# A change to a kernel

A Trainium2 kernel in raw Bass. Each change is traced through the code before it is run; then its result is given, and at the end why.

## The inputs

From the reference program:

~~~python
D_MODEL = 1024
BATCH = 1
SEQ = 128
DEPTH = 2
DEC_BATCH = 1
DEC_SEQ = 512
PAST_LEN = 128
GRID_W = 64
CHUNK = 128
N_MIXERS = 2
N_A = (DEPTH + 1) // 2
N_B = DEPTH // 2
A_HEADS = 4
A_DV = D_MODEL // A_HEADS
A_DK = A_DV // 2
A_IN = 2 * A_HEADS * A_DK + 2 * A_HEADS * A_DV + 4 * A_HEADS
A_FBIAS_LO = 3.0
A_FBIAS_HI = 6.0
B_HEADS = 8
B_DK = D_MODEL // B_HEADS
B_DV = 2 * D_MODEL // B_HEADS
B_IN = 2 * B_HEADS * B_DK + 2 * B_HEADS * B_DV
B_DECAY_BASE = 5.0
ROPE_BASE = 10000.0
D_FF = ((8 * D_MODEL // 3 + 127) // 128) * 128
CONV_W = 3
EPS = 1e-6
kernel_name = 'hybrid_mlstm_retention_diffusion_step'
F32 = jnp.float32
_drawn_inputs = setup_inputs
def setup_inputs(seed: int = 0) -> dict:
    key = jax.random.key(seed)
    ks = jax.random.split(key, 32)
    nrm = lambda k, shape, s: jax.random.normal(k, shape, F32) * s
    f_bias = jnp.linspace(A_FBIAS_LO, A_FBIAS_HI, A_HEADS, dtype=F32)
    b_gate = nrm(ks[10], (N_A, 4, A_HEADS), 0.1)
    b_gate = b_gate.at[:, 1].add(f_bias).at[:, 3].add(f_bias)
    decay = B_DECAY_BASE + jnp.arange(B_HEADS, dtype=F32) + nrm(ks[14], (N_B, 2, B_HEADS), 0.1)
    return {
        'x_prompt': nrm(ks[0], (BATCH, SEQ, D_MODEL), 1.0),
        'x_sample': nrm(ks[1], (DEC_BATCH, DEC_SEQ, D_MODEL), 1.0),
        'state_mlstm_C': nrm(ks[2], (DEC_BATCH, N_A, 2, A_HEADS, A_DK, A_DV), 0.5),
        'state_mlstm_n': nrm(ks[3], (DEC_BATCH, N_A, 2, A_HEADS, A_DK), 0.5),
        'state_mlstm_m': nrm(ks[4], (DEC_BATCH, N_A, 2, A_HEADS), 1.0),
        'state_ret_S': nrm(ks[5], (DEC_BATCH, N_B, 2, B_HEADS, B_DK, B_DV), 1.0),
        'c': nrm(ks[6], (DEC_BATCH, D_MODEL), 1.0),
        'c_ctx': nrm(ks[7], (D_MODEL,), 1.0),
        'norm_gain': 1.0 + nrm(ks[8], (DEPTH, 4, D_MODEL), 0.02),
        'ada_w': nrm(ks[9], (DEPTH, D_MODEL, 6 * D_MODEL), 0.5 * D_MODEL ** -0.5),
        'ada_b': nrm(ks[11], (DEPTH, 6 * D_MODEL), 0.1),
        'ml_w_in': nrm(ks[12], (N_A, D_MODEL, A_IN), D_MODEL ** -0.5),
        'ml_b_gate': b_gate,
        'ml_norm': 1.0 + nrm(ks[13], (N_A, A_HEADS, A_DV), 0.02),
        'ml_w_out': nrm(ks[15], (N_A, A_HEADS * A_DV, D_MODEL), (A_HEADS * A_DV) ** -0.5),
        'ret_w_in': nrm(ks[16], (N_B, D_MODEL, B_IN), D_MODEL ** -0.5),
        'ret_decay': decay,
        'ret_norm': 1.0 + nrm(ks[17], (N_B, B_HEADS, B_DV), 0.02),
        'ret_w_out': nrm(ks[18], (N_B, B_HEADS * B_DV, D_MODEL), (B_HEADS * B_DV) ** -0.5),
        'ffn_w_up': nrm(ks[19], (DEPTH, D_MODEL, 2 * D_FF), D_MODEL ** -0.5),
        'ffn_conv': nrm(ks[20], (DEPTH, CONV_W, 2 * D_FF), 0.5),
        'ffn_conv_b': nrm(ks[21], (DEPTH, 2 * D_FF), 0.02),
        'ffn_w_down': nrm(ks[22], (DEPTH, D_FF, D_MODEL), D_FF ** -0.5),
    }
def setup_inputs(seed=0):
    import zlib
    import numpy as np
    out = dict(_drawn_inputs(seed))
    spreads = {}
    factors = {'ml_norm': 7.803, 'ret_norm': 8.0, 'ffn_conv_b': 4.188}
    for name, (base, spread) in spreads.items():
        noise = np.random.default_rng([zlib.crc32(name.encode()), seed]).standard_normal(out[name].shape)
        drawn = base * np.exp(spread * noise) if base else spread * noise
        out[name] = __import__('jax').numpy.asarray(drawn.astype(out[name].dtype))
    for name, factor in factors.items():
        out[name] = (out[name] * factor).astype(out[name].dtype)
    return out
~~~

## The kernel

This version passes the check below. Parts that the changes do not touch are left out, as marked.

~~~python
from contextlib import ExitStack, contextmanager
import math
import numpy as np
import concourse.bass as bass
from concourse import mybir
F32 = mybir.dt.float32
F32R = mybir.dt.float32r
ACT = mybir.ActivationFunctionType
ALU = mybir.AluOpType
ds = bass.ds
P = 128
D_MODEL = 1024
KT = D_MODEL // P
PROMPT = 128
SAMPLE = 512
TOK = PROMPT + SAMPLE
HALF = TOK // 2
CH = TOK // P
# ... lines 19 to 21 left out
FT = D_FF // P
HALVES = (FT // 2 - 1, FT // 2 + 1)
A_HEADS, B_HEADS = 4, 8
DK, DV = 128, 256
EPS = 1e-6
SLOTS = 4
UNIT = 2048
# ... lines 29 to 40 left out
        self.n, self.turn, self.per = 0, None, 0
    def now(self, back=0):
        n = self.n - back
        return n if self.turn is None else self.turn * self.per + n
    def add(self, k=1):
        self.n += k
        return self.now()
# ... lines 48 to 58 left out
        tally.turn = None
def hybrid_step(nc, x_prompt, x_sample, st_C, st_n, st_m, st_S, c_lat, c_ctx, norm_gain, ada_w, ada_b,
# ... lines 61 to 63 left out
    with ExitStack() as ctx:
        def sb(name, shape, stack=ctx, dt=F32):
            return stack.enter_context(nc.sbuf_tensor(name, shape, dt))
# ... lines 67 to 81 left out
        sq_y = sq[:, 0, :].rearrange("p (n t) -> p n t", n=2)
# ... lines 83 to 90 left out
        ident, mean_w, ones = common[:, 0:P], common[:, P:2 * P], common[:, 2 * P:3 * P]
        h_both = sb("h_both", [P, 2 * KT, TOK], dt=F32R)
        u_high, u_low = h_both[:, 0:KT, :], h_both[:, KT:2 * KT, :]
        w_high = [sb(f"w_high{s}", [P, UNIT], dt=F32R) for s in range(2)]
        ring, ring_low = [], []
# ... lines 96 to 104 left out
            hT = sb("hT", [P, 2 * B_HEADS, TOK], place)
        hT_low = sb("hT_low", [P, 2 * B_HEADS, TOK], mixer, F32R)
        h_units = hT[:, :, :].rearrange("p a t -> p (a t)").rearrange("p (n m) -> p n m", m=UNIT)
# ... lines 108 to 145 left out
        zcol = sb("zcol", [P, 2, B_HEADS], ret_mem)
        cdcol = sb("cdcol", [P, 2, B_HEADS], ret_mem)
        XI = sb("XI", [P, 2, B_HEADS, P], ret_mem)
# ... lines 149 to 159 stand in the diff
        for s in range(2, SLOTS):
            sb(f"ring_hole{s}", [P, UNIT], io_mem)
        rows = sb("rows", [P, 5, P], io_mem)
        xin = sb("xin", [P, CH, D_MODEL], io_mem)
        io_mem.close()
        krt = hT[:, 0, :]
        early = hT[:, 1:8, :].rearrange("p a t -> p (a t)")[:, 0:2 * UNIT].rearrange("p (s m) -> p s m", s=2)
        PJ = ctx.enter_context(nc.psum_tensor("PJ", [P, 2, 2, 512], F32))
        AT = ctx.enter_context(nc.psum_tensor("AT", [P, 4, 512], F32))
# ... lines 169 to 171 left out
        mean_half = [AT[:, 2 + b, 0:HALF] for b in range(2)]
# ... lines 173 to 175 left out
        ring_full = [sem(f"ring_full{s}") for s in range(SLOTS)]
        made = [sem(f"made{s}") for s in range(SLOTS)]
# ... lines 178 to 181 left out
        early_full, early_made = [sem("early_full0"), sem("early_full1")], [sem("early_made0"), sem("early_made1")]
        gates_in = sem("gates_in")
        h_split, l_split = [sem("h_split0"), sem("h_split1")], [sem("l_split0"), sem("l_split1")]
# ... lines 185 to 189 left out
        sqy_ready, sqy_added = sem("sqy_ready"), sem("sqy_added")
        sqx_ready, sqx_added, sqx_used = sem("sqx_ready"), sem("sqx_added"), sem("sqx_used")
        std_ready, sum_zero, stat_full = sem("std_ready"), sem("sum_zero"), sem("stat_full")
# ... lines 193 to 199 left out
        o_full, o_free, var_ready, hstd_ready = sem("o_full"), sem("o_free"), sem("var_ready"), sem("hstd_ready")
# ... lines 201 to 213 left out
        w_out = [ml_w_out, ret_w_out]
        OUT0_FULL = 2
        OUT0_HALF = KT - OUT0_FULL
        OUT0_HIGH = (None, h_units_high[:, 4, :], h_units_high[:, 3, :], h_units_high[:, 2, :])
        DOWN_HALF = 2 * KT
        EVACS_BEFORE_ML = 3
# ... lines 220 to 235 stand in the diff
            return KT + 2 * KT * gap + KT * b + k + 1
        FFN = (("up", HALVES[0] // 2, 0), ("down", KT // 2, 0), ("up", HALVES[1] // 2, HALVES[0]),
               ("down", KT // 2, HALVES[0]))
# ... lines 239 to 244 left out
        def _(sp):
            uses = [Tally() for _ in range(SLOTS)]
            def load(slot, src, k, width, outputs):
                if uses[slot].turn is not None or uses[slot].n > 0:
                    sp.wait_ge(made[slot], uses[slot].now())
                dst = ring[slot][:, 0:k * width].rearrange("p (k m) -> p k m", k=k)
                sp.dma_start(dst, src.rearrange("(k p) m -> p k m", p=P)).then_inc(ring_full[slot], 16)
                uses[slot].add(outputs)
            def per(*outputs):
                return {f"s{s}": (uses[s], n) for s, n in enumerate(outputs)}
            splits = [Tally(), Tally()]
# ... lines 256 to 268 left out
            def ada_unit(part, k):
                layer, first = PARTS[part]
                return ada_w[layer, k * P:(k + 1) * P, first * P:first * P + UNIT]
            def load_ada(part, k, slot):
                if uses[slot].n > 0:
                    sp.wait_ge(made[slot], uses[slot].now())
                sp.dma_start(ring[slot][:, :], ada_unit(part, k)).then_inc(ring_full[slot], 16)
                uses[slot].add()
            def load_early(n):
                if n >= 2:
                    sp.wait_ge(early_made[n % 2], n // 2)
                sp.dma_start(early[:, n % 2, :], ada_unit(P_EARLY[n // KT], n % KT)).then_inc(early_full[n % 2], 16)
# ... lines 281 to 286 stand in the diff
            sp.dma_start(rows[:, 2, :], cr[0:P, :]).then_inc(rows_in, 16)
            sp.dma_start(rows[:, 3, :], cr[P:2 * P, :]).then_inc(rows_in, 16)
            sp.dma_start(rows[0:8, 4, :], cr[2 * P:264, :]).then_inc(rows_in, 16)
            sp.dma_start(rows[8:96, 4, :], ffn_conv_b.rearrange("l (t m) -> (l t) m", m=P)).then_inc(rows_in, 16)
            sp.dma_start(xin[:, 0, :], x_prompt[0]).then_inc(x_in[0], 16)
            for c in range(1, CH):
                sp.dma_start(xin[:, c, :], x_sample[0, (c - 1) * P:c * P, :]).then_inc(x_in[c], 16)
            for k in range(KT):
                load_ada(P_START, k, k % SLOTS)
            for layer in range(DEPTH):
# ... lines 297 to 309 left out
                if layer == 0:
# ... lines 311 to 337 left out
                    for k, place in enumerate(GAP_FROM):
                        if place == "hT":
# ... lines 340 to 346 stand in the diff
                        sp.wait_ge(l_split[s], splits[s].now())
                        sp.dma_start(ring[s][:, 0:KT * 256].rearrange("p (k m) -> p k m", k=KT),
                                     w[0, :, s * hk:s * hk + 256].rearrange("(k p) m -> p k m", p=P)).then_inc(ring_full[s], 16)
                        uses[s].add(2)
                    sp.wait_ge(made[1], ffn_done)
                    with loop(sp, GROUPS[layer] - 1, **per(4, 4, CH, CH)) as g:
                        load_v(g)
                        load_gates(g)
# ... lines 355 to 365 stand in the diff
                up, down = ffn_w_up[layer], ffn_w_down[layer]
                for kind, turns, first in FFN:
                    start = kind == "up" and first == 0
                    for again in range(2 if kind == "down" and first > 0 else 1):
                        with loop(sp, turns - start, sp0=(splits[0], 1), sp1=(splits[1], 1)) as i:
                            for s in range(2):
                                sp.wait_ge(l_split[s], splits[s].add())
# ... lines 373 to 498 left out
        def _(a):
# ... lines 500 to 530 left out
            def step_of_half(gap, i):
                if i == 0:
                    half_std(0)
                if gap < 3:
                    for k in ADD_AT[gap][i]:
                        square_x(gap, 0, k)
                    if i == STD_AT[gap]:
                        half_std(0)
                    for n in range(SPLIT_AT[gap][i], SPLIT_AT[gap][i + 1]):
                        if n == 0 or (n % 2 == 1 and n < 2 * KT - 1):
                            high_half(gap, 0, (n + 1) // 2)
            def second_half(gap, weights):
                half_std(1)
                if gap < 3:
                    weights()
# ... lines 546 to 566 stand in the diff
                a.activation(w_high[s % 2][:, :], ring[s][:, :], ACT.Copy).then_inc(h_split[s % 2], 1)
            def high_to(s):
                a.wait_ge(ring_full[s], landed[s].add() * 16)
                a.activation(OUT0_HIGH[s], ring[s][:, :], ACT.Copy).then_inc(h_split[s % 2], 1)
            def ada_row_out(part):
                if part in P_EARLY:
                    a.wait_ge(early_made[1], KT // 2 * part)
                elif part == P_OUT:
                    a.wait_ge(early_made[1], KT // 2 * part)
                elif part == P_GAP:
                    for s in (2, 3):
                        outs[s].add()
# ... lines 579 to 588 stand in the diff
            def scaling_start(after):
# ... lines 590 to 595 left out
            def pj(slot):
                a.wait_ge(made[slot], outs[slot].add())
                pjn.add()
                free[(pjn.n - 1) % 2].add()
                return (pjn.n - 1) % 2
# ... lines 601 to 643 left out
            for layer in range(DEPTH):
# ... lines 645 to 790 left out
                if layer == 0:
# ... lines 792 to 795 left out
                    for m in range(OUT0_FULL):
# ... lines 797 to 799 left out
                        a.activation(uT[:, m, :].rearrange("p (b t) -> p b t", b=2), PJ[:, s, :, 0:HALF], ACT.Copy
# ... lines 801 to 803 left out
                    for t in range(2 * OUT0_HALF):
                        b, m = t // OUT0_HALF, OUT0_FULL + t % OUT0_HALF
# ... lines 806 to 836 stand in the diff
                        a.activation(conv[:, b, :].rearrange("p (b t) -> p b t", b=2), PJ[:, s, :, 0:HALF],
                                     ACT.Identity, scale=cols[:, ds(t + (COL_CONV + (layer * 3 + 1) * 2 * FT + b * FT), 1)],
                                     bias=cols[:, ds(t + (COL_CONVB + layer * 2 * FT + b * FT), 1)]).then_inc(conv_begun, 1)
                        if b == 0:
                            a.wait_ge(pj_free[s], free[s].now())
# ... lines 842 to 854 left out
                for kind, turns, first in FFN:
# ... lines 856 to 862 left out
                    elif first == 0:
                        with loop(a, turns, **tallies) as i:
                            for j in range(2):
                                down_tile(j)
                                high_weights(j)
                    else:
                        gap = 2 * layer + 1
# ... lines 870 to 881 stand in the diff
            for n, (c, half) in enumerate(OUT_ORDER):
# ... lines 883 to 885 left out
                a.activation(xin[:, c, half * 4 * P:(half + 1) * 4 * P], out_bank[n], ACT.Copy).then_inc(out_by_scalar, 1)
        @block.vector
        def _(v):
            own, pjn, stn = Tally(), Tally(), Tally()
            free, cvn, gen, hd = [Tally(), Tally()], Tally(), Tally(), Tally()
            turnn = Tally()
            outs = [Tally() for _ in range(SLOTS)]
# ... lines 893 to 895 left out
            def pj(slot):
                v.wait_ge(made[slot], outs[slot].add())
                pjn.add()
                return (pjn.n - 1) % 2
# ... lines 900 to 946 left out
            def step_of_half(gap, i):
                if i == 0:
                    half_rstd(0)
                add_y(gap, 0, ADD_AT[gap][i])
                if gap < 3:
                    if i == STD_AT[gap]:
                        half_rstd(0)
                    split_half(gap, 0, SPLIT_AT[gap][i], SPLIT_AT[gap][i + 1])
            def second_half(gap, between):
                half_rstd(1)
                add_y(gap, 1, range(KT))
                if gap < 3:
                    between()
                    half_rstd(1)
                    split_half(gap, 1, 0, 2 * KT)
            def low_h(k):
                v.wait_ge(hth_ready, [0, 2 * A_HEADS][layer] + k + 1)
                low = h_both[:, KT + k, :] if layer == 0 else hT_low[:, k, :]
                v.tensor_tensor(low, hT[:, k, :], h_both[:, k, :].bitcast(F32), ALU.subtract).then_inc(htl_ready, 1)
            def low_to(s):
                v.wait_ge(h_split[s % 2], highs[s % 2].add())
# ... lines 968 to 977 stand in the diff
                                ).then_inc(l_split[s % 2], 1)
# ... lines 979 to 1016 left out
            for layer in range(DEPTH):
# ... lines 1018 to 1259 left out
                if layer == 0:
                    low_to(1)
                    for k in range(2, 2 * A_HEADS):
                        low_h(k)
                    low_to(2)
                    low_to(3)
# ... lines 1266 to 1271 stand in the diff
                        modulate(P_OUT)
                        pre_factor(1, 0)
                        low_weights(1)
                    second_half(0, parameters)
                    modulate(P_GAP)
# ... lines 1277 to 1279 left out
                    for s in range(1, SLOTS):
                        outs[s].add(4)
                    for s in (2, 3):
                        outs[s].add()
                else:
                    for k in range(10, 2 * B_HEADS):
# ... lines 1286 to 1295 stand in the diff
                        if u == 2 * KT - 2:
                            low_weights(0)
                        if u >= KT - 1:
                            step_of_half(2, u - KT + 1)
# ... lines 1300 to 1306 stand in the diff
                    v.wait_ge(conv_begun, cvn.add())
                    pieces = ((0, 0, 1, PROMPT), (0, PROMPT, (HALF - PROMPT) // GRID_W, GRID_W),
# ... lines 1309 to 1339 left out
                for kind, turns, first in FFN:
# ... lines 1341 to 1347 left out
                    else:
# ... lines 1349 to 1354 left out
                        else:
                            gap = 2 * layer + 1
                            for t in range(DOWN_HALF):
                                j, m, b = t % 2, t % KT, t // KT
                                s = pj(j)
# ... lines 1360 to 1370 stand in the diff
            for n in range(OUT_BY_VECTOR, len(OUT_ORDER)):
                c, half = OUT_ORDER[n]
# ... lines 1373 to 1375 left out
        def _(pe):
            full = [Tally() for _ in range(SLOTS)]
            pjn, free = Tally(), [Tally(), Tally()]
            hrn, splits = Tally(), [Tally(), Tally()]
# ... lines 1380 to 1385 left out
            def pj_slot():
                s = pjn.n % 2
                pjn.add()
                pe.wait_ge(pj_free[s], free[s].now())
                free[s].add()
                return s
# ... lines 1392 to 1395 left out
                pe.matmul(rstd[:, 512:TOK], ones, d[:, 512:TOK], start=True, stop=True).then_inc(rstd_full, 1)
# ... lines 1397 to 1406 stand in the diff
            def x_stat_second(gap, k):
                pe.wait_ge(sqx_ready, 2 * KT * gap + KT + k + 1)
                pe.matmul(mean_half[1], mean_w, sq_x[:, k % 2, :], start=(k == 0), stop=(k == KT - 1)
                          ).then_inc(sqx_used if k < KT - 1 else stat_full, 1)
            pe.wait_ge(const_in, 16)
            pe.wait_ge(rows_in, 160)
            s = pj_slot()
# ... lines 1414 to 1416 left out
            def silu(k):
# ... lines 1418 to 1436 stand in the diff
                ins.then_inc(early_made[n % 2], 1)
            def ada_turn(part):
                pe.wait_ge(ada_row, part + 1)
                if part > 0:
                    pe.wait_ge(mod_ready, part)
                for t in range(4):
                    ins = pe.transpose(AT[:, 0, t * P:(t + 1) * P], ada_rows[:, t * P:(t + 1) * P], ident)
                ins.then_inc(ada_done, 1)
            def project_split(weights_high, weights_low, kts, at, step, high, low, s, source_ready=None):
                for k in range(kts):
                    if source_ready:
                        split, before = source_ready
# ... lines 1449 to 1455 left out
            def half_tile(weights_high, weights_low, kts, at, step, high, low, s, b, before=None):
                for k in range(kts):
                    if before:
                        before(k)
                    for n, (w, x) in enumerate(((weights_high, high), (weights_high, low), (weights_low, high))):
                        ins = pe.matmul(PJ[:, s, b, 0:HALF], w[:, at + k * step:at + k * step + P],
# ... lines 1462 to 1468 stand in the diff
                        pe.wait_ge(ul_ready, u_count(gap, b, k))
                        for m in range(2):
                            at = ats[m] + k * step
                            for n, (w, x) in enumerate(((weights_high, u_high), (weights_high, u_low), (weights_low, u_high))):
                                ins = pe.matmul(PJ[:, slots[m], b, 0:HALF], w[:, at:at + P], x[:, k, b * HALF:(b + 1) * HALF],
# ... lines 1474 to 1485 stand in the diff
                for k in range(KT):
                    ins = pe.transpose(PJ[:, s, k // 4, (k % 4) * P:(k % 4 + 1) * P], xin[:, c, k * P:(k + 1) * P], ident)
# ... lines 1488 to 1494 stand in the diff
            for layer in range(DEPTH):
# ... lines 1496 to 1510 left out
                def split_unit(slot):
                    full[slot].add()
                    pe.wait_ge(l_split[slot % 2], splits[slot % 2].add())
# ... lines 1514 to 1583 left out
                def between(n):
                    early_step(n, P_EARLY[n // KT], n % KT)
                    if n == 9:
                        ada_turn(P_EARLY[0])
                if layer == 0:
# ... lines 1589 to 1593 left out
                    for g in range(GROUPS[0]):
# ... lines 1595 to 1602 left out
                        for hh in range(2):
# ... lines 1604 to 1635 left out
                            for c in range(CH):
# ... lines 1637 to 1644 left out
                                ins.then_inc(o_full, 1)
                            if hh == 0:
                                gate(2)
                            elif not last:
                                q_tile(1)
                            else:
                                out_ahead((1, (1, 2, 3, 4, 5)))
# ... lines 1652 to 1658 stand in the diff
                    def ret_group(last):
                        kv()
                        pe.wait_ge(rope_ready, ron.add())
                        for hh in range(2):
                            pe.wait_ge(h_ready, hrn.now())
# ... lines 1664 to 1704 left out
                if layer == 0:
                    pe.wait_ge(h_ready, A_HEADS)
                    out_ahead((0, range(KT - 2, KT)), (1, range(KT - 2, KT)))
                    late = 2 * KT
                    def gap_step(k):
                        nonlocal late
                        if GAP_FROM[k] == "hT":
# ... lines 1712 to 1718 stand in the diff
                        if b == 0 and m % 2 == 0:
                            split_unit(j)
                        def before(k):
                            if t == 0:
                                pe.wait_ge(htl_ready, k + 1)
                            if t == OUT0_HALF and k == 5:
# ... lines 1725 to 1730 stand in the diff
                            early_step(late, P_OUT, t - 2)
                            late += 1
                        elif t == 2 + KT:
                            ada_turn(P_OUT)
                            gap_step(0)
# ... lines 1736 to 1762 stand in the diff
                        pe.wait_ge(l_split[j], splits[j].add())
                        for b in range(out_per):
                            s = pj_slot()
                            if kind == "up":
                                ins = project_split(w_high[j], w_low[j], KT, b * KT * P, P, u_high, u_low, s)
# ... lines 1768 to 1770 left out
                    if kind == "down" and first > 0:
                        gap = 2 * layer + 1
                        for t in range(DOWN_HALF):
                            j, b = t % 2, t // KT
                            pe.wait_ge(l_split[j], splits[j].add())
                            def before(k):
                                if t == 0:
# ... lines 1778 to 1785 stand in the diff
                    begun = 0
# ... lines 1787 to 1804 left out
            pe.wait_ge(x_added, 2 * KT * 3 + KT)
# ... lines 1806 to 1812 stand in the diff
                for k in range(4 * n - 8, 4 * n - 4):
# ... lines 1814 to 1848 left out
        for part, sign in enumerate((-1.0, 1.0)):
# ... lines 1850 to 1853 left out
def kernel(**inputs):
# ... lines 1855 to 1859 left out
    for name, a in {**given, **{"k_" + n: a for n, a in shape_constants().items()}}.items():
        arrays[f"in_{name}"] = a
        args.append(nc.dram_tensor(f"in_{name}", a.shape, mybir.dt.from_np(a.dtype), kind="ExternalInput").ap())
    for i, shape in enumerate(_OUTS):
        args.append(nc.dram_tensor(f"out_{i}", shape, F32, kind="ExternalOutput").ap())
    args.append(nc.dram_tensor("x_saved_dram", (P, KT, TOK), F32, kind="Internal").ap())
# ... lines 1866 to 1868 left out
~~~

## The check

Each version is built for the chip and then run in the instruction-level simulator with its race detector on. The run must end, and the outputs must be finite and agree with the reference within bounds. A version can fail by a data race, a semaphore race, a deadlock, NaN or inf, wrong values, a read of memory that it has not written, or a refusal by the build. The simulator fills memory that was never written with NaN and refuses most reads of bytes that still belong to an earlier tile.

## Change 1, to the kernel above

~~~diff
--- before.py
+++ after.py
@@ -149,11 +149,19 @@
         Sst = sb("Sst", [P, 2, 4, DV], ret_mem)
         swapped = Sst[:, :, :, :].rearrange("p d s v -> p (d s v)").rearrange("p (q t) -> p q t", t=SAMPLE)
         ret_mem.close()
+        turn_mem = ExitStack()
+        sb("turn_hole", [P, 4 * B_HEADS], turn_mem)
+        turn, turn_low = [], []
+        for s in range(2):
+            with ExitStack() as place:
+                turn.append(sb(f"turn{s}", [P, UNIT], place))
+            turn_low.append(sb(f"turn_low{s}", [P, UNIT], turn_mem, F32R))
+        turn_mem.close()
         mixer.close()
         ffn_mem = ExitStack()
+        w_low = [sb(f"w_low{s}", [P, UNIT], ffn_mem, F32R) for s in range(2)]
         act_high = sb("act_high", [P, max(HALVES), TOK], ffn_mem, F32R)
         act_low = sb("act_low", [P, max(HALVES), TOK], ffn_mem, F32R)
-        w_low = [sb(f"w_low{s}", [P, UNIT], ffn_mem, F32R) for s in range(2)]
         conv = sq
         ffn_mem.close()
         io_mem = ExitStack()
@@ -220,16 +228,20 @@
         EVACS_BEFORE_RET = EVACS_BEFORE_ML + 9 * GROUPS[0] + (OUT0_FULL + 2 * OUT0_HALF + KT + DOWN_HALF) // 2 + FT
         PARTS = [(0, 0), (0, 16), (0, 32), (1, 0), (1, 16), (1, 32)]
         P_START, P_EARLY, P_OUT, P_GAP, P_TURN = 0, (1, 2), 3, 4, 5
-        GAP_FROM = ("hT", "hT", "ring2", "hT", "hT", "ring3", "hT", "hT")
+        GAP_FROM = ("hT", "hT", "turn0", "hT", "hT", "turn1", "hT", "hT")
         GAP_EARLY = 2
+        OUT1_SLOT = (2, 3, 0, 1, 2, 3, 0, 1, 2, 3, 0, 1, 2, 3)
+        TURN_N = 2 * KT + KT + GAP_FROM.count("hT")
+        OUT1_N = TURN_N + KT - len(OUT1_SLOT)
         GROUP = ((0, PROMPT), (PROMPT, TOK))
         HALF_GROUPS = (((0, 0, PROMPT), (1, PROMPT, HALF)), ((1, HALF, TOK),))
         ADD_AT = (((), (0, 1), (2, 3, 4), (5, 6, 7), (), (), ()),
-                  ((0, 1), (2, 3, 4), (5, 6, 7), (), (), (), (), (), ()),
-                  ((0, 1), (2, 3, 4, 5, 6, 7), (), (), (), (), (), (), ()),
-                  ((0, 1), (2, 3, 4), (5, 6, 7), (), (), (), (), (), ()))
-        STD_AT = (4, 3, 2)
-        SPLIT_AT = ((0, 0, 0, 0, 0, 0, 4, 16), (0, 0, 0, 0, 3, 7, 11, 14, 16, 16), (0, 0, 0, 3, 7, 11, 15, 16, 16, 16))
+                  ((0,), (1, 2), (3, 4), (5, 6, 7), (), (), (), (), ()),
+                  ((0, 1, 2), (3, 4, 5), (6, 7), (), (), (), (), (), ()),
+                  ((0,), (1, 2), (3, 4), (5, 6, 7), (), (), (), (), ()))
+        STD_AT = (4, 4, 3)
+        SPLIT_AT = ((0, 0, 0, 0, 0, 0, 4, 16), (0, 0, 0, 0, 0, 0, 3, 7, 10, 16), (0, 0, 0, 0, 3, 7, 11, 16, 16, 16))
+        DOWN_WIDE = HALVES[1] * P
         def sums_of(gap, b):
             return 15 * gap + ((10 if gap == 0 else 8) if b == 0 else 15)
         def u_count(gap, b, k):
@@ -281,6 +293,24 @@
             def load_late(n, part, k):
                 sp.wait_ge(early_made[n % 2], n // 2)
                 sp.dma_start(h_units[:, n % 2, :], ada_unit(part, k)).then_inc(early_full[n % 2], 16)
+            def load_gap(k, n):
+                sp.wait_ge(made[2 + n], uses[2 + n].now())
+                sp.dma_start(turn[n][:, :], ada_unit(P_GAP, k)).then_inc(ring_full[2 + n], 16)
+                uses[2 + n].add()
+            def load_turn(k):
+                n = TURN_N + k
+                sp.wait_ge(early_made[n % 2], n // 2)
+                sp.dma_start(turn[n % 2][:, :], ada_unit(P_TURN, k)).then_inc(early_full[n % 2], 16)
+            def load_out1(u):
+                m = u % KT
+                if u < len(OUT1_SLOT):
+                    load(OUT1_SLOT[u], w_out[1][0, :, m * P:(m + 1) * P], 2 * KT, P, 1)
+                else:
+                    n = OUT1_N + u
+                    sp.wait_ge(early_made[n % 2], n // 2)
+                    sp.dma_start(turn[n % 2][:, :].rearrange("p (k m) -> p k m", m=P),
+                                 w_out[1][0, :, m * P:(m + 1) * P].rearrange("(k p) m -> p k m", p=P)
+                                 ).then_inc(early_full[n % 2], 16)
             sp.wait_ge(rows_zero, 1)
             sp.dma_start(rows[0:96, 1, :], ada_b.rearrange("l (t m) -> (l t) m", m=P)).then_inc(rows_in, 16)
             cr = ffn_conv.rearrange("l w (t m) -> (l w t) m", m=P)
@@ -340,7 +370,7 @@
                             load_late(late, P_GAP, k)
                             late += 1
                         else:
-                            load_ada(P_GAP, k, 2 if place == "ring2" else 3)
+                            load_gap(k, 0 if place == "turn0" else 1)
                 else:
                     ffn_done = uses[1].now()
                     for s in range(2):
@@ -355,11 +385,15 @@
                         load_qk(g + 1)
                     load_v(GROUPS[layer] - 1)
                     load_gates(GROUPS[layer] - 1)
-                    for u in range(2 * KT):
-                        m = u % KT
-                        load(2 + u % 2, w_out[1][0, :, m * P:(m + 1) * P], 2 * KT, P, 1)
-                        if 1 <= u <= KT:
-                            load_ada(P_TURN, u - 1, (u - 1) % 2)
+                    for u in range(4):
+                        load_out1(u)
+                    sp.wait_ge(o_full, CH * A_HEADS + B_HEADS)
+                    load_turn(0)
+                    load_turn(1)
+                    for u in range(4, 2 * KT):
+                        load_out1(u)
+                        if 5 <= u < 3 + KT:
+                            load_turn(u - 3)
                     for s in range(2):
                         splits[s].add(3 * GROUPS[1] + KT)
                         start_up(s)
@@ -546,21 +580,29 @@
                     for k in range(KT):
                         square_x(gap, 1, k)
                     half_std(1)
+                    if gap == 0:
+                        ada_row_out(P_GAP)
                     for k in range(KT):
                         high_half(gap, 1, k)
             def high_h(k, heads):
                 a.wait_ge(h_ready, heads)
                 a.activation(h_both[:, k, :], hT[:, k, :], ACT.Copy).then_inc(hth_ready, 1)
-            def y_half(gap, n, m, b, slot):
-                s = pj(slot)
+            def y_half(gap, n, m, b, s):
                 square_y(gap, n, PJ[:, s, b, 0:HALF])
                 a.activation(uT[:, m, b * HALF:(b + 1) * HALF], PJ[:, s, b, 0:HALF], ACT.Copy).then_inc(pj_free[s], 1)
-            def high_weights(s, before=None):
+            def high_weights(s, wide=UNIT):
                 a.wait_ge(ring_full[s], landed[s].add(2) * 16)
                 a.wait_ge(made[s], outs[s].now())
-                if before is not None:
-                    a.wait_ge(made[before], outs[before].now())
-                a.activation(w_high[s][:, :], ring[s][:, :], ACT.Copy).then_inc(h_split[s], 1)
+                a.activation(w_high[s][:, 0:wide], ring[s][:, 0:wide], ACT.Copy).then_inc(h_split[s], 1)
+            def high_out1(u):
+                if u < len(OUT1_SLOT):
+                    slot = OUT1_SLOT[u]
+                    src = ring[slot]
+                    a.wait_ge(ring_full[slot], landed[slot].add() * 16)
+                else:
+                    src = turn[u % 2]
+                    a.wait_ge(early_full[u % 2], 16 * ((OUT1_N + u) // 2 + 1))
+                a.activation(w_high[u % 2][:, :], src[:, :], ACT.Copy).then_inc(h_split[u % 2], 1)
             def high_unit(s, before):
                 a.wait_ge(ring_full[s], landed[s].add() * 16)
                 a.wait_ge(made[before], outs[before].now())
@@ -579,10 +621,12 @@
                         landed[s].add()
                     a.wait_ge(early_made[1], KT // 2 * P_OUT + (KT - GAP_EARLY) // 2)
                     a.wait_ge(made[3], outs[3].now())
+                elif part == P_TURN:
+                    a.wait_ge(early_made[1], (TURN_N + KT) // 2)
                 else:
-                    for s in range(SLOTS) if part == P_START else range(2):
-                        outs[s].add(KT // (SLOTS if part == P_START else 2))
-                    a.wait_ge(made[3 if part == P_START else 1], outs[3 if part == P_START else 1].now())
+                    for s in range(SLOTS):
+                        outs[s].add(KT // SLOTS)
+                    a.wait_ge(made[3], outs[3].now())
                 if part > 0:
                     a.wait_ge(ada_done, part)
                 a.activation(ada_rows, ada_sums, ACT.Copy).then_inc(ada_row, 1)
@@ -806,31 +850,37 @@
                         i = t - OUT0_HALF
                         if i >= 0:
                             step_of_half(0, i)
-                        y_half(0, 2 * OUT0_FULL + t, m, b, m // 2)
+                        y_half(0, 2 * OUT0_FULL + t, m, b, pj(m // 2))
                         if i == 2:
                             high_weights(0)
                         if i == 3:
                             ada_row_out(P_OUT)
                     step_of_half(0, OUT0_HALF)
                     second_half(0, lambda: high_weights(1))
-                    ada_row_out(P_GAP)
                 else:
                     for k in range(2 * B_HEADS - 2, 2 * B_HEADS):
                         high_h(k, A_HEADS + B_HEADS)
                     for u in range(2 * KT):
-                        i = u - KT
-                        y_half(2, u, u % KT, u // KT, 2 + u % 2)
+                        if u < len(OUT1_SLOT):
+                            a.wait_ge(made[OUT1_SLOT[u]], outs[OUT1_SLOT[u]].add())
+                        else:
+                            a.wait_ge(early_made[u % 2], (OUT1_N + u) // 2 + 1)
+                        pjn.add()
+                        s = (pjn.n - 1) % 2
+                        free[s].add()
+                        if u == KT - 1:
+                            y_half(2, u, u % KT, u // KT, s)
                         if u + 2 < 2 * KT:
-                            high_unit(2 + u % 2, 2 + u % 2)
+                            high_out1(u + 2)
+                        elif u + 2 == 2 * KT:
+                            high_weights(0)
+                        if u != KT - 1:
+                            y_half(2, u, u % KT, u // KT, s)
                         if u == KT:
                             ada_row_out(P_TURN)
-                            for s in range(2):
-                                landed[s].add(KT // 2)
-                        if u == 2 * KT - 2:
-                            high_weights(0, 2)
-                        if i >= -1:
-                            step_of_half(2, i + 1)
-                    second_half(2, lambda: high_weights(1, 3))
+                        if u >= KT - 1:
+                            step_of_half(2, u - KT + 1)
+                    second_half(2, lambda: high_weights(1))
                 def up_pair(t, tile, s_in):
                     for b in range(2):
                         s = pj(s_in)
@@ -870,12 +920,15 @@
                         for t in range(DOWN_HALF):
                             j, m, b = t % 2, t % KT, t // KT
                             s = down_tile(j)
+                            if t != KT - 1:
+                                if t + 2 < DOWN_HALF:
+                                    high_weights(j, DOWN_WIDE)
+                                elif t + 2 == DOWN_HALF and layer == 0:
+                                    high_unit(0, 0)
                             a.wait_ge(pj_free[s], free[s].now())
                             square_y(gap, t, uT[:, m, b * HALF:(b + 1) * HALF])
-                            if t + 2 < DOWN_HALF:
-                                high_weights(j)
-                            elif t + 2 == DOWN_HALF and layer == 0:
-                                high_unit(0, 0)
+                            if t == KT - 1:
+                                high_weights(j, DOWN_WIDE)
                             if t >= KT - 1:
                                 step_of_half(gap, t - KT + 1)
                         second_half(gap, lambda: high_unit(1, 1))
@@ -968,10 +1021,16 @@
                 v.tensor_tensor(ring_low[s][:, :], ring[s][:, :], OUT0_HIGH[s].bitcast(F32), ALU.subtract
                                 ).then_inc(l_split[s % 2], 1)
             highs = [Tally(), Tally()]
-            def low_weights(s):
+            def low_weights(s, wide=UNIT):
                 v.wait_ge(h_split[s], highs[s].add())
-                v.tensor_tensor(w_low[s][:, :], ring[s][:, :], w_high[s][:, :].bitcast(F32), ALU.subtract
+                v.tensor_tensor(w_low[s][:, 0:wide], ring[s][:, 0:wide], w_high[s][:, 0:wide].bitcast(F32), ALU.subtract
                                 ).then_inc(l_split[s], 1)
+            def low_out1(u):
+                src, low = ((ring[OUT1_SLOT[u]], ring_low[OUT1_SLOT[u]]) if u < len(OUT1_SLOT) else
+                            (turn[u % 2], turn_low[u % 2]))
+                v.wait_ge(h_split[u % 2], highs[u % 2].add())
+                v.tensor_tensor(low[:, :], src[:, :], w_high[u % 2][:, :].bitcast(F32), ALU.subtract
+                                ).then_inc(l_split[u % 2], 1)
             def low_unit(s):
                 v.wait_ge(h_split[s % 2], highs[s % 2].add())
                 v.tensor_tensor(ring_low[s][:, :], ring[s][:, :], w_high[s % 2][:, :].bitcast(F32), ALU.subtract
@@ -1266,6 +1325,7 @@
                     v.wait_ge(x_back, 16)
                     for i in range(OUT0_HALF + 1):
                         if i == 4:
+                            v.wait_ge(made[2], outs[2].now(-4))
                             low_weights(0)
                         step_of_half(0, i)
                     def parameters():
@@ -1286,10 +1346,10 @@
                         low_h(k)
                     for u in range(2 * KT):
                         if u + 2 < 2 * KT:
-                            low_unit(2 + u % 2)
+                            low_out1(u + 2)
                         if u == KT - 1:
                             v.wait_ge(x_back, 32)
-                        if u == KT + 1:
+                        if u == KT + 2:
                             modulate(P_TURN)
                             pre_factor(1, 1)
                             post_factor(1, 1)
@@ -1300,7 +1360,7 @@
                     second_half(2, lambda: low_weights(1))
                     pjn.add(2 * KT)
                     for s in range(SLOTS):
-                        outs[s].add(KT // 2 if s < 2 else KT)
+                        outs[s].add(OUT1_SLOT.count(s))
                 def taps(t, b):
                     s = pjn.n % 2
                     pjn.add()
@@ -1360,11 +1420,11 @@
                                 y = uT[:, m, b * HALF:(b + 1) * HALF]
                                 v.tensor_tensor(y, PJ[:, s, b, 0:HALF], y, ALU.add).then_inc(pj_free[s], 1)
                                 if t + 2 < DOWN_HALF:
-                                    low_weights(j)
-                                elif t + 2 == DOWN_HALF and layer == 0:
-                                    low_unit(0)
+                                    low_weights(j, DOWN_WIDE)
                                 if t >= KT - 1:
                                     step_of_half(gap, t - KT + 1)
+                                if t + 2 == DOWN_HALF and layer == 0:
+                                    low_unit(0)
                             second_half(gap, lambda: low_unit(1))
                         for s in range(2):
                             free[s].n = pjn.n // 2
@@ -1397,10 +1457,11 @@
             def y_stat(gap, b):
                 pe.wait_ge(sqy_added, sums_of(gap, b))
                 ins = pe.matmul(mean_half[b], mean_w, sum_half[:, b, :], start=True, stop=(b == 0))
-                if b == 1:
-                    pe.wait_ge(sqy_ready, 2 * KT * (gap + 1))
-                    ins = pe.matmul(mean_half[b], mean_w, sq_y[:, 1, :], start=False, stop=True)
-                ins.then_inc(stat_full, 1)
+                if b == 0:
+                    ins.then_inc(stat_full, 1)
+            def y_stat_last(gap):
+                pe.wait_ge(sqy_ready, 2 * KT * (gap + 1))
+                pe.matmul(mean_half[1], mean_w, sq_y[:, 1, :], start=False, stop=True).then_inc(stat_full, 1)
             def x_stat_first(gap):
                 pe.wait_ge(sqx_added, KT * (gap + 1))
                 pe.matmul(mean_half[0], mean_w, sum_half[:, 0, :], start=True, stop=True).then_inc(stat_full, 1)
@@ -1418,19 +1479,19 @@
                 return silu_c[:, 0:32] if k == 0 else silu_c[:, 30 + 2 * k:32 + 2 * k]
             def ada_out(j, k):
                 return ada_sums[32 * j:32 * j + (32 if k == 0 else 2), :]
-            def ada_step(part, k, slot):
+            def ada_step(part, k, slot, rows_at):
                 if k == 0 and part > 0:
                     pe.wait_ge(ada_row, part)
                 unit(slot)
                 for j in range(4):
-                    ins = pe.matmul(ada_out(j, k), silu(k), ring[slot][:, j * 512:(j + 1) * 512],
+                    ins = pe.matmul(ada_out(j, k), silu(k), rows_at[:, j * 512:(j + 1) * 512],
                                     start=(k == 0), stop=(k == KT - 1))
                 ins.then_inc(made[slot], 1)
             def early_step(n, part, k):
                 if k == 0:
                     pe.wait_ge(ada_row, part)
                 pe.wait_ge(early_full[n % 2], 16 * (n // 2 + 1))
-                rows_at = early[:, n % 2, :] if n < 2 * KT else h_units[:, n % 2, :]
+                rows_at = early[:, n % 2, :] if n < 2 * KT else h_units[:, n % 2, :] if n < TURN_N else turn[n % 2]
                 for j in range(4):
                     ins = pe.matmul(ada_out(j, k), silu(k), rows_at[:, j * 512:(j + 1) * 512],
                                     start=(k == 0), stop=(k == KT - 1))
@@ -1462,7 +1523,7 @@
                                         x[:, k, b * HALF:(b + 1) * HALF],
                                         start=(k == 0 and n == 0), stop=(k == kts - 1 and n == 2))
                 return ins
-            def lead_pair(gap, weights_high, weights_low, ats, step, slot, beside):
+            def lead_pair(gap, weights_high, weights_low, ats, step, slot, beside, between=None):
                 slots = [pj_slot(), pj_slot()]
                 for b in range(2):
                     for k in range(KT):
@@ -1474,12 +1535,15 @@
                                                 start=(k == 0 and n == 0), stop=(k == KT - 1 and n == 2))
                             if b == 1 and k == KT - 1:
                                 ins.then_inc(made[slot], 1)
-                        if b == 0 and k == 1:
-                            y_stat(gap, 1)
+                        if b == 0 and k == 0:
+                            y_stat_last(gap)
                     if b == 0:
                         for k in range(KT):
                             x_stat_second(gap, k)
-                            beside(k)
+                            if beside:
+                                beside(k)
+                        if between:
+                            between()
             for c in range(CH):
                 pe.wait_ge(x_in[c], 16)
                 s = pj_slot()
@@ -1488,7 +1552,7 @@
                 ins.then_inc(turned, 1)
             pe.wait_ge(silu_ready, 2)
             for k in range(KT):
-                ada_step(P_START, k, k % SLOTS)
+                ada_step(P_START, k, k % SLOTS, ring[k % SLOTS])
                 if k == 1:
                     first_rstd()
             ada_turn(P_START)
@@ -1652,7 +1716,7 @@
                             turn_back()
                 else:
                     split_unit(0)
-                    lead_pair(1, w_high[0], ring_low[0], (0, P), 256, 0, lambda k: None)
+                    lead_pair(1, w_high[0], ring_low[0], (0, P), 256, 0, None)
                     hrn.n = scn.n = A_HEADS
                     stc.n, qzn.n = 2 * A_HEADS, 2 * A_HEADS
                     pe.wait_ge(ml_zero, 6)
@@ -1712,7 +1776,8 @@
                             early_step(late, P_GAP, k)
                             late += 1
                         else:
-                            ada_step(P_GAP, k, 2 if GAP_FROM[k] == "ring2" else 3)
+                            n = 0 if GAP_FROM[k] == "turn0" else 1
+                            ada_step(P_GAP, k, 2 + n, turn[n])
                     for t in range(2 * OUT0_HALF):
                         b, m = t // OUT0_HALF, OUT0_FULL + t % OUT0_HALF
                         j = m // 2
@@ -1725,6 +1790,8 @@
                                 y_stat(0, 0)
                             if t == OUT0_HALF + 4 and k == 4:
                                 x_stat_first(0)
+                            if t == 2 * OUT0_HALF - 1 and k == KT - 1:
+                                y_stat(0, 1)
                         half_tile(OUT0_HIGH[j], ring_low[j], KT, (m % 2) * P, 2 * P, h_both[:, 0:KT, :], h_both[:, KT:, :],
                                   pj_slot(), b, before).then_inc(made[j], 1)
                         if 2 <= t < 2 + KT:
@@ -1736,27 +1803,34 @@
                         elif t == 3 + KT:
                             gap_step(1)
                     pe.wait_ge(l_split[0], splits[0].add())
-                    lead_pair(0, w_high[0], w_low[0], (0, KT * P), P, 0, lambda k: gap_step(k) if k >= GAP_EARLY else None)
-                    ada_turn(P_GAP)
+                    lead_pair(0, w_high[0], w_low[0], (0, KT * P), P, 0,
+                              lambda k: gap_step(k) if k >= GAP_EARLY else None, lambda: ada_turn(P_GAP))
                 else:
                     out_ahead_split((0, range(10, 2 * KT)), (1, range(10, 2 * KT)))
-                    ada_step(P_TURN, 0, 0)
+                    early_step(TURN_N, P_TURN, 0)
                     for u in range(2, 2 * KT):
                         j, b = u % 2, u // KT
-                        split_unit(2 + j)
+                        if u < len(OUT1_SLOT):
+                            split_unit(OUT1_SLOT[u])
+                            low, tile_made = ring_low[OUT1_SLOT[u]], made[OUT1_SLOT[u]]
+                        else:
+                            pe.wait_ge(l_split[j], splits[j].add())
+                            low, tile_made = turn_low[j], early_made[j]
                         def before(k):
                             if u == KT and k == 6:
                                 y_stat(2, 0)
-                            if u == KT + 1 and k == KT:
+                            if u == KT + 2 and k == 2:
                                 ada_turn(P_TURN)
-                            if u == KT + 2 and k == 4:
+                            if u == KT + 3 and k == 6:
                                 x_stat_first(2)
-                        half_tile(w_high[j], ring_low[2 + j], 2 * KT, 0, P, h_both, hT_low, pj_slot(), b, before
-                                  ).then_inc(made[2 + j], 1)
+                            if u == 2 * KT - 1 and k == KT + 3:
+                                y_stat(2, 1)
+                        half_tile(w_high[j], low, 2 * KT, 0, P, h_both, hT_low, pj_slot(), b, before
+                                  ).then_inc(tile_made, 1)
                         if u <= KT:
-                            ada_step(P_TURN, u - 1, (u - 1) % 2)
+                            early_step(TURN_N + u - 1, P_TURN, u - 1)
                     pe.wait_ge(l_split[0], splits[0].add())
-                    lead_pair(2, w_high[0], w_low[0], (0, KT * P), P, 0, lambda k: None)
+                    lead_pair(2, w_high[0], w_low[0], (0, KT * P), P, 0, None)
                 for kind, turns, first in FFN:
                     out_per = 2 if kind == "up" else 1
                     def ffn_unit(j, source_ready=None):
@@ -1778,8 +1852,10 @@
                                     pe.wait_ge(act_ready, FT * layer + first + k + 1)
                                 if t == KT and k == 6:
                                     y_stat(gap, 0)
-                                if gap < 3 and t == KT + 3 and k == 7:
+                                if gap < 3 and t == KT + 4 and k == 8:
                                     x_stat_first(gap)
+                                if t == DOWN_HALF - 1 and k == 9:
+                                    y_stat(gap, 1)
                             half_tile(w_high[j], w_low[j], HALVES[1], 0, P, act_high, act_low, pj_slot(), b, before
                                       ).then_inc(made[j], 1)
                         continue
@@ -1806,7 +1882,7 @@
             for n in range(2):
                 for k in range(4 * n, 4 * n + 4):
                     out_turn(n, k)
-            y_stat(3, 1)
+            y_stat_last(3)
             for s in range(2):
                 pe.wait_ge(pj_free[s], free[s].now())
             for n in range(2, 4):
~~~

### Trace

1. The hunks, in order.
 - Memory: `turn`, `turn_low` are laid in `turn_mem` behind a hole; `w_low` moves ahead of `act_high`.
 - Constants: `GAP_FROM`, `OUT1_SLOT`, `TURN_N`, `OUT1_N`, `ADD_AT`, `STD_AT`, `SPLIT_AT`, `DOWN_WIDE`.
 - SP: `load_gap`, `load_turn`, `load_out1`, and a new layer 1 load order behind `o_full`.
 - Scalar: `ada_row_out(P_GAP)` moves into `second_half`; `y_half` takes a bank; `high_weights` takes a width; `high_out1`; the P_TURN row wait; the out1 loop; the down loop order.
 - Vector: `low_weights` width, `low_out1`, a wait on `made[2]`, modulate at KT+2, the `outs` additions, `low_unit(0)` after the step.
 - PE: `y_stat` is split into two, `ada_step` takes `rows_at`, `early_step` reads `turn`, `lead_pair` gets `between`, and the statistics points move.

2. Memory. Is `turn[s]` overlapped by `turn_low[s]`? `turn.append(sb(...place))` is closed before `turn_low` is allocated in `turn_mem`, so both start at the same address, as `ring` and `ring_low` may. The subtract `low_out1` then writes in place over its source, element for element. `turn[1]` is allocated after `turn_low[0]`, so it follows it. In place fp32 tensor_tensor on identical addresses reads each element before writing it. Besides `low_out1` itself, the readers of `turn` as fp32 are `early_step`, `ada_step` for the P_GAP units and `high_out1`, the last before the low write of the same unit. This aliasing is deliberate.

3. TURN_N and OUT1_N. `GAP_FROM.count("hT")` is 6, so TURN_N = 16+8+6 = 30. `late` starts at 16, P_OUT uses 16..23, P_GAP uses 24..29. TURN_N = 30 fits. P_TURN uses 30..37. OUT1_N = 30+8-14 = 24, so u=14 gives n=38 and u=15 gives n=39.

4. Early semaphores. `load_turn(k)` waits `early_made[n%2] >= n//2`: for n=30, 15 even steps (0..28). For n=38, `early_made[0] >= 19`: evens 0..36 number 19. `high_out1(14)` waits `early_full[0] >= 16*((24+14)//2+1) = 320`, i.e. 20 loads, evens 0..38. Right. Scalar waits `early_made[0] >= 38//2+1 = 20` for tile u=14, and 20 for u=15 with n=39: odds 1..39 are 20. Right. `ada_row_out(P_TURN)`: `early_made[1] >= 38//2 = 19`: odds 1..37 are 19. Right. The last matmul of the part is n=37, odd. PE is in order, so that covers n=36.

5. Order of P_TURN against `ada_row`. `early_step` with k=0 waits `ada_row >= 5`, which P_GAP supplied.

6. OUT1_SLOT counts: slot 2 at u=0,4,8,12 (4); slot 3 at 1,5,9,13 (4); slot 0 at 2,6,10 (3) and slot 1 at 3,7,11 (3). The tuple (2,3,0,1,2,3,0,1,2,3,0,1,2,3) has 14 entries; correct. Vector adds `OUT1_SLOT.count(s)`. Scalar adds one per tile through `outs[...].add()`. SP adds one per `load`. For u=0 and 1 PE runs `out_ahead_split`, whose made increments are in left-out lines (on slots 2 and 3 presumably, as before).

7. SP order. `load_out1(u)` for u=2 and 3 loads rings 0 and 1. Before the change these held P_TURN units, so the wait on `made[slot]` covers the last v/gate unit. Then `sp.wait_ge(o_full, CH*A_HEADS + B_HEADS)` = 20+8 = 28. Does `o_full` reach 28? In layer 0 it increments once per chunk c per hh per g: 5·2·GROUPS[0]. GROUPS[0] with 4 heads and hh in 2 is 2, giving 20 = CH*A_HEADS. In layer 1 `ret_group` increments are in left-out lines; B_HEADS matches either one per head (8) or another count. `high_h(k, A_HEADS+B_HEADS)` counts one `h_ready` per head, and one-per-head `o_full` is plausible. If the total is larger, 28 would be early; the deciding line is left out.

8. What does the wait protect? `turn` lies in `mixer` space after `ret_mem` closes, so on the retention buffers, after a hole of 4*B_HEADS = 32 columns, which equals zcol plus cdcol (2·8 each, 32 in all) if these come first. `XI` and `Sst` behind it are overwritten. DMA of `turn` after every output matmul of retention: last reads by PE of Q/K/state are before the last `o_full`. GpSimd's reads of `XI` feed `qz` and precede PE. Could a state update of Sst by vector after the last `o_full` remain? The updates of `Sst` come before `st_ready`, on which PE waits ahead of `o_full`. `cdcol` lives in the hole. The hole may guard the part used by output scaling.

9. P_GAP use in layer 0. `load_gap(k, n)` writes `turn[n]` with `made[2+n] >= uses`. Which layer 0 mixer memory lies there? The mLSTM buffers share the mixer. The wait is on the last use of ring 2/3, an output tile after `hT` is complete: slot 2's `made[2]` at its unit. Before those tiles, PE waits `h_ready`=A_HEADS, so all mLSTM matmuls are done. Also made[2] in the gap: tiles of ring j = m//2 for b 0 and 1, so m=4,5, b=1 must finish, t=8,9. The wait is consistent with the h-chain having ended, and `htl_ready`.

10. Then ret_mem for layer 1 is written later; retention constants loading (XI, zcol) into the region: does it occur before gap_step reads? P_GAP units in `turn` are read in `lead_pair(0)` k=2 and 5. Vector or scalar writes of XI/cdcol may come in layer 0's end or layer 1's start, in left-out lines. `act_low` of ffn_mem also overlaps.

11. ffn_mem against `turn`. `w_low` now comes first in ffn_mem, at the mixer's start. `low_weights(0)` in layer 0 at i==4 writes `w_low[0]`. The mixer starts with buffers whose layout is left out; `hT_low` is the first visible mixer buffer and the region of `ring_low` aliasing. In layer 0 low goes to `h_both`, not to `hT_low`. In layer 1 `hT_low` is read by `half_tile` for all u up to 15 while `low_weights(0)` at u=14 writes `w_low[0]`. 
 The first mixer buffers must be identified. `io_mem` opens at the same base and places `ring_hole2`, `ring_hole3` first, so rings 2 and 3 sit at the mixer's start, 4096 columns. So `w_low[0]`, `w_low[1]` lie exactly on rings 2 and 3, not on `hT_low`.

12. Is ring 2 free when `w_low[0]` is written? Layer 0: the new `made[2]` wait with `now(-4)` is n+4, the tiles m=4,5 for b=0,1, last at t=9. Scalar's squares up to then need vector steps 0..3 only, so no cycle. `w_low[1]` follows `high_weights(1)`, issued after scalar drained every slot 3 tile. P_GAP no longer uses these rings. Layer 1: `low_weights(0)` follows `high_weights(0)`, which follows scalar's wait for tile 14; MATMULs complete in program order (the Trainium skill's TensorE page), so tile 12, ring 2's last, is done. Tile 13 is done before `w_low[1]`. For layer 1's loads of rings 2 and 3, `made[1] >= ffn_done` covers the last down tile. This corrects step 11.

13. `act_high` now begins at column 4096, over `hT`. `h_units` 0 and 1 are read by gap steps in `lead_pair(0)` at b=0; its made increments come at b=1, so activations are written afterwards. Total extent is unchanged.

14. Out1 pace. Loads 4..10 wait on tiles u-4; `load_turn(7)` at u=10 waits tile 6 and step n=35, which runs after tile 6. PE needs n=37 after tile 8. Load 14 waits step 36, run after tile 7. No cycle. `high_out1(u+2)` comes after tile u is made, so `w_high[u%2]` is free.

15. Statistics. Gap 2: `STD_AT` 3 is u=10; scalar waits `x_stat_first(2)` in tile 11, whose unit was split at vector u=9; adds end at i=2, u=9. Gap 1: STD at t=11, statistic in tile 12, split at t=10; adds end at t=10. `modulate(P_TURN)` at u=10 waits on a turn inside tile 10, and vector reaches it after tile 10.

16. `SPLIT_AT` 10 is even: can scalar's n=9 need vector's n=10? The passing table had 14 at an equal cut, and scalar's condition (0 and odd n) pairs each high with vector's same n. It closes.

17. `y_stat(gap,1)` in the last tile waits the 15th sum, from tile 14's square, independent of tile 15. It opens bank 3; `y_stat_last` continues with `start=False`, other matmuls between use other banks. Final-layer out turns precede it, and previously a start in bank 3 followed them too.

18. `ada_turn(P_GAP)` between halves waits `ada_row` 5; scalar gives it after the second `half_std(1)`, which x_stat_second has already fed. `mod_ready` 4 comes from `parameters()`, which waits only on `high_weights(1)`. No cycle.

19. `DOWN_WIDE` = 12·128 = 1536 equals the half's K tiles; scalar and vector use the same width. At t=7 the square's `pj_free` wait precedes vector's `h_split` wait, so it proceeds.

20. The counts, aliases and orders close. The riskiest access is the DMA into `turn[0]` over retention memory, held by `o_full >= 28`; the count per head is in left-out lines. The forecast is a pass.

Verdict before the run: it passes the check (chance of passing: 77 in 100).

### Result

The version passed the check.

## Why change 1 passed

A near version failed with a data race:

~~~text
RaceCondition: Single-core race (core 0)
WRITE(w_low0) without proper synchronization with prior op READ(turn_low1) which is PE instruction #8798, but this WRITE is only synchronized with PE instructions through #8795.
Prior Instruction I-11555 :  PE Matmult out=[dt.float32@PJ_set+1536:[[2048, 128], [1, 320]]] in=[dt.float32r@h_both_set+320:[[10240, 128], [1, 320]], dt.float32r@turn_low1_set:[[2048, 128], [1, 128]]] start_tensor_calc=False stop_tensor_calc=False tile_size=(128, 128) tile_position=(0, 0) 
[cut]
~~~

From that version to this one (the hunks that bear on the fault; 5 others are left out):

~~~diff
--- before.py
+++ after.py
@@ -160,7 +160,7 @@
         mixer.close()
         ffn_mem = ExitStack()
+        w_low = [sb(f"w_low{s}", [P, UNIT], ffn_mem, F32R) for s in range(2)]
         act_high = sb("act_high", [P, max(HALVES), TOK], ffn_mem, F32R)
         act_low = sb("act_low", [P, max(HALVES), TOK], ffn_mem, F32R)
-        w_low = [sb(f"w_low{s}", [P, UNIT], ffn_mem, F32R) for s in range(2)]
         conv = sq
         ffn_mem.close()
@@ -229,5 +229,5 @@
         PARTS = [(0, 0), (0, 16), (0, 32), (1, 0), (1, 16), (1, 32)]
         P_START, P_EARLY, P_OUT, P_GAP, P_TURN = 0, (1, 2), 3, 4, 5
-        GAP_FROM = ("hT", "hT", "ring2", "hT", "hT", "ring3", "hT", "hT")
+        GAP_FROM = ("hT", "hT", "turn0", "hT", "hT", "turn1", "hT", "hT")
         GAP_EARLY = 2
         OUT1_SLOT = (2, 3, 0, 1, 2, 3, 0, 1, 2, 3, 0, 1, 2, 3)
@@ -1322,4 +1326,5 @@
                     for i in range(OUT0_HALF + 1):
                         if i == 4:
+                            v.wait_ge(made[2], outs[2].now(-4))
                             low_weights(0)
                         step_of_half(0, i)
~~~

In layer 1, `low_weights(0)` at u = 14 writes `w_low[0]` while tile u = 15 may still read `turn_low[1]`. The wait chain behind that write reaches only tile 14's `early_made[0]`, on which scalar waits before `high_weights(0)`; nothing makes it wait for tile 15. The two buffers must therefore share no bytes.

The line that secures this is the `w_low` allocation, now first in `ffn_mem`. Judging by the `ring_hole` entries of `io_mem`, `w_low` then lies on rings 2 and 3. Their last readers are tiles 12 and 13, which PE completes before tile 14.

In the near version `w_low` came after `act_high` and `act_low`. Its message names WRITE(w_low0) against a Matmult reading `turn_low1`, with output at PJ+1536 (s = 1, b = 1), which fits tile 15. The sync reached #8795, short of #8798.

The move puts layer 0's `w_low[0]` on ring 2 as well. So `GAP_FROM` takes two units through `turn`, and `v.wait_ge(made[2], outs[2].now(-4))` covers ring 2's four tiles, the last at t = 9. The rule comes from the message and the code. The in-order completion of matmuls comes from the Trainium skill.

On a chip. No chip run of this version is shown, and a pass in the simulator leaves that open.

The trace in hindsight. The forecast was right. Step 12 decided it: `w_low` on rings 2 and 3, tiles 12 and 13 done, and the `made[2]` wait in layer 0 recounted to t = 9. It never set `w_low[0]` against `turn_low[1]` during tile 15, the pair that raced in the near version, and step 20 ranked `o_full` as the riskiest access instead. Step 18 is false: "waits only on `high_weights(1)`"; `modulate(P_OUT)` stands before `low_weights(1)`, so the fourth `mod_ready` does not need it. Steps 6, 7, 8, 10 and 13 rested on left-out lines or a guessed layout. Step 17 misplaces the last layer's order: its "previously a start in bank 3 followed them too" puts the start after the out turns, but `y_stat(gap, 1)` at `t == DOWN_HALF - 1` now opens bank 3 before them, and only `y_stat_last(3)` follows the turns of n = 0 and 1. Step 16 leaned on the older table. The pass settles, for the simulator, the count of 28 and the retention aliases left open in steps 7, 8 and 10.

To carry over. When scratch buffers of different lifetimes share addresses, pair each early write of the next phase with the last tile still reading the old phase, and check that either the placement or a wait separates them.
